# FoX q/k RMS-norm head sums moved from fp32 matmuls to float32r high/low pairs, with new split buffers and a partly unrolled vector loop

A Trainium2 kernel in raw Bass, reviewed for correctness before it was run.

## The reference

~~~python
import math
import jax
import jax.numpy as jnp
from jax import lax
import numpy as np
D_MODEL = 1024
BATCH = 1
SEQ = 512
DEPTH = 2
N_META = 16
RMS_EPS = 1e-6
GN_EPS = 64e-5
RWKV_HEADS = 12
RWKV_HEAD_DIM = 64
RWKV_DIM = RWKV_HEADS * RWKV_HEAD_DIM
DECAY_LORA = 64
AAA_LORA = 64
GATE_LORA = 128
RWKV_COLS = 3 * RWKV_DIM + DECAY_LORA + AAA_LORA + GATE_LORA
S5_DIM = D_MODEL - RWKV_DIM
S5_GROUP = 16
S5_GROUPS = S5_DIM // S5_GROUP
S5_STATE = 64
EVEN_IN = RWKV_COLS + S5_DIM
FOX_HEADS = 16
FOX_HEAD_DIM = D_MODEL // FOX_HEADS
ODD_IN = 3 * D_MODEL + FOX_HEADS
Q_BLOCK = 128
D_FF = 2816
CONV_WIDTH = 3
N_EVEN = (DEPTH + 1) // 2
N_ODD = DEPTH // 2
kernel_name = 'hybrid_rwkv7_s5_fox_convffn'
def rms_norm(x, gain):
    xf = x.astype(jnp.float32)
    y = xf * lax.rsqrt(jnp.mean(xf * xf, axis=-1, keepdims=True) + RMS_EPS)
    return (y * gain.astype(jnp.float32)).astype(x.dtype)
def token_shift(p, mu):
    prev = jnp.pad(p, ((0, 0), (1, 0), (0, 0)))[:, :-1]
    return p + (prev - p) * mu
def rwkv7_step(state, inp):
    r_t, w_t, k_t, v_t, kk_t, ka_t = inp
    sa = jnp.einsum('bhvk,bhk->bhv', state, -kk_t)
    state = (state * w_t[:, :, None, :] + sa[..., None] * ka_t[:, :, None, :]
             + v_t[..., None] * k_t[:, :, None, :])
    return state, jnp.einsum('bhvk,bhk->bhv', state, r_t)
def rwkv7_mix(p, mu, w0, w2, a0, a2, g2, k_k, k_a, r_k, ln_w, ln_b):
    bsz, length, _ = p.shape
    hd = (bsz, length, RWKV_HEADS, RWKV_HEAD_DIM)
    p = token_shift(p.astype(jnp.float32), mu)
    splits = [RWKV_DIM, 2 * RWKV_DIM, 3 * RWKV_DIM, 3 * RWKV_DIM + DECAY_LORA,
              3 * RWKV_DIM + DECAY_LORA + AAA_LORA]
    r, k, v, wd, ad, gd = jnp.split(p, splits, axis=-1)
    w = -jax.nn.softplus(-(w0 + jnp.tanh(wd) @ w2)) - 0.5
    decay = jnp.exp(-jnp.exp(w))
    a = jax.nn.sigmoid(a0 + ad @ a2)
    g = jax.nn.sigmoid(gd) @ g2
    kk = (k * k_k).reshape(hd)
    kk = kk / jnp.maximum(jnp.sqrt(jnp.sum(kk * kk, axis=-1, keepdims=True)), 1e-12)
    k = k * (1.0 + (a - 1.0) * k_a)
    r, k, v, decay, a = [t.reshape(hd) for t in (r, k, v, decay, a)]
    xs = tuple(jnp.moveaxis(t, 1, 0) for t in (r, decay, k, v, kk, kk * a))
    state0 = jnp.zeros((bsz, RWKV_HEADS, RWKV_HEAD_DIM, RWKV_HEAD_DIM), jnp.float32)
    _, y = lax.scan(rwkv7_step, state0, xs)
    y = jnp.moveaxis(y, 0, 1)
    mean = jnp.mean(y, axis=-1, keepdims=True)
    var = jnp.mean((y - mean) ** 2, axis=-1, keepdims=True)
    y = ((y - mean) * lax.rsqrt(var + GN_EPS) * ln_w.reshape(RWKV_HEADS, RWKV_HEAD_DIM)
         + ln_b.reshape(RWKV_HEADS, RWKV_HEAD_DIM))
    bonus = jnp.sum(r * k * r_k, axis=-1, keepdims=True) * v
    return (y + bonus).reshape(bsz, length, RWKV_DIM) * g
def complex_linear_combine(e1, e2):
    ar1, ai1, br1, bi1 = e1
    ar2, ai2, br2, bi2 = e2
    return (ar2 * ar1 - ai2 * ai1,
            ar2 * ai1 + ai2 * ar1,
            ar2 * br1 - ai2 * bi1 + br2,
            ar2 * bi1 + ai2 * br1 + bi2)
def s5_mix(u, a_re, a_im, log_dt, b_re, b_im, c_re, c_im, d_skip, glu_w, glu_b):
    bsz, length, _ = u.shape
    f32 = jnp.float32
    uf = u.astype(f32)
    ug = uf.reshape(bsz, length, S5_GROUPS, S5_GROUP)
    a_re = a_re.astype(f32)
    a_im = a_im.astype(f32)
    dt = jnp.exp(log_dt.astype(f32))[:, None]
    mag = jnp.exp(a_re * dt)
    lam_re = mag * jnp.cos(a_im * dt)
    lam_im = mag * jnp.sin(a_im * dt)
    den = a_re * a_re + a_im * a_im
    z_re = ((lam_re - 1.0) * a_re + lam_im * a_im) / den
    z_im = (lam_im * a_re - (lam_re - 1.0) * a_im) / den
    bb_re = z_re[..., None] * b_re - z_im[..., None] * b_im
    bb_im = z_re[..., None] * b_im + z_im[..., None] * b_re
    bu_re = jnp.einsum('gnc,blgc->blgn', bb_re, ug)
    bu_im = jnp.einsum('gnc,blgc->blgn', bb_im, ug)
    shape_a = (1, length, S5_GROUPS, S5_STATE)
    elems = (jnp.broadcast_to(lam_re, shape_a), jnp.broadcast_to(lam_im, shape_a), bu_re, bu_im)
    _, _, h_re, h_im = lax.associative_scan(complex_linear_combine, elems, axis=1)
    y = (jnp.einsum('gcn,blgn->blgc', c_re, h_re)
         - jnp.einsum('gcn,blgn->blgc', c_im, h_im)).reshape(bsz, length, S5_DIM)
    y = jax.nn.gelu(y + d_skip * uf)
    return y * jax.nn.sigmoid(y @ glu_w + glu_b)
def fox_mix(p, b_f, q_gain, k_gain):
    bsz, length, _ = p.shape
    hd = (bsz, length, FOX_HEADS, FOX_HEAD_DIM)
    q, k, v, f_pre = jnp.split(p.astype(jnp.float32), [D_MODEL, 2 * D_MODEL, 3 * D_MODEL], axis=-1)
    q = rms_norm(q.reshape(hd), q_gain)
    k = rms_norm(k.reshape(hd), k_gain)
    v = v.reshape(hd)
    log_f = jax.nn.log_sigmoid(f_pre + b_f)
    cum = jnp.transpose(jnp.cumsum(log_f, axis=1), (0, 2, 1))
    q, k, v = [jnp.transpose(t, (0, 2, 1, 3)) for t in (q, k, v)]
    scale = FOX_HEAD_DIM ** -0.5
    n_blocks = (length - N_META) // Q_BLOCK
    bounds = [(0, N_META)] + [(N_META + i * Q_BLOCK, N_META + (i + 1) * Q_BLOCK)
                              for i in range(n_blocks)]
    outs = []
    for s0, s1 in bounds:
        logits = (jnp.einsum('bhqd,bhkd->bhqk', q[:, :, s0:s1], k[:, :, :s1]) * scale
                  + cum[:, :, s0:s1, None] - cum[:, :, None, :s1])
        causal = jnp.arange(s1)[None, :] <= jnp.arange(s0, s1)[:, None]
        probs = jax.nn.softmax(jnp.where(causal, logits, -jnp.inf), axis=-1)
        outs.append(jnp.einsum('bhqk,bhkd->bhqd', probs, v[:, :, :s1]))
    o = jnp.concatenate(outs, axis=2)
    return jnp.transpose(o, (0, 2, 1, 3)).reshape(bsz, length, D_MODEL)
def conv_gated_mlp(x, w_up, conv_w, conv_b, w_down):
    h = x @ w_up
    h = lax.conv_general_dilated(h, conv_w[:, None, :].astype(h.dtype), (1,),
                                 [(CONV_WIDTH - 1, 0)],
                                 dimension_numbers=('NWC', 'WIO', 'NWC'),
                                 feature_group_count=2 * D_FF) + conv_b
    gate, val = jnp.split(h, 2, axis=-1)
    return (jax.nn.silu(gate) * val) @ w_down
def setup_inputs(seed: int = 0) -> dict:
    key = jax.random.key(seed)
    ks = iter(jax.random.split(key, 40))
    f32 = jnp.float32
    def nrm(shape, scale):
        return scale * jax.random.normal(next(ks), shape, f32)
    n_lin = jnp.arange(RWKV_DIM, dtype=f32) / (RWKV_DIM - 1)
    w0_base = -6.5 + 5.0 * n_lin ** 0.85
    a_im_base = jnp.pi * jnp.arange(S5_STATE, dtype=f32)
    return {
        'x': nrm((BATCH, SEQ, D_MODEL), 1.0),
        'meta_tokens': nrm((N_META, D_MODEL), 1.0),
        'mix_norm': 1.0 + nrm((DEPTH, D_MODEL), 0.02),
        'ffn_norm': 1.0 + nrm((DEPTH, D_MODEL), 0.02),
        'even_w_in': nrm((N_EVEN, D_MODEL, EVEN_IN), D_MODEL ** -0.5),
        'even_w_out': nrm((N_EVEN, D_MODEL, D_MODEL), D_MODEL ** -0.5),
        'rwkv_mu': jax.random.uniform(next(ks), (N_EVEN, RWKV_COLS), f32),
        'rwkv_w0': w0_base[None] + nrm((N_EVEN, RWKV_DIM), 0.1),
        'rwkv_w2': nrm((N_EVEN, DECAY_LORA, RWKV_DIM), 0.1 * DECAY_LORA ** -0.5),
        'rwkv_a0': nrm((N_EVEN, RWKV_DIM), 0.1),
        'rwkv_a2': nrm((N_EVEN, AAA_LORA, RWKV_DIM), AAA_LORA ** -0.5),
        'rwkv_g2': nrm((N_EVEN, GATE_LORA, RWKV_DIM), GATE_LORA ** -0.5),
        'rwkv_k_k': 0.85 + nrm((N_EVEN, RWKV_DIM), 0.02),
        'rwkv_k_a': 1.0 + nrm((N_EVEN, RWKV_DIM), 0.02),
        'rwkv_r_k': nrm((N_EVEN, RWKV_HEADS, RWKV_HEAD_DIM), 0.1),
        'rwkv_ln_w': 1.0 + nrm((N_EVEN, RWKV_DIM), 0.02),
        'rwkv_ln_b': nrm((N_EVEN, RWKV_DIM), 0.02),
        's5_a_re': -0.5 + nrm((N_EVEN, S5_GROUPS, S5_STATE), 0.01),
        's5_a_im': a_im_base[None, None] + nrm((N_EVEN, S5_GROUPS, S5_STATE), 0.01),
        's5_log_dt': jax.random.uniform(next(ks), (N_EVEN, S5_GROUPS), f32,
                                        minval=math.log(1e-3), maxval=math.log(1e-1)),
        's5_b_re': nrm((N_EVEN, S5_GROUPS, S5_STATE, S5_GROUP), (2 * S5_GROUP) ** -0.5),
        's5_b_im': nrm((N_EVEN, S5_GROUPS, S5_STATE, S5_GROUP), (2 * S5_GROUP) ** -0.5),
        's5_c_re': nrm((N_EVEN, S5_GROUPS, S5_GROUP, S5_STATE), S5_STATE ** -0.5),
        's5_c_im': nrm((N_EVEN, S5_GROUPS, S5_GROUP, S5_STATE), S5_STATE ** -0.5),
        's5_d': nrm((N_EVEN, S5_DIM), 1.0),
        's5_glu_w': nrm((N_EVEN, S5_DIM, S5_DIM), S5_DIM ** -0.5),
        's5_glu_b': nrm((N_EVEN, S5_DIM), 0.02),
        'odd_w_in': nrm((N_ODD, D_MODEL, ODD_IN), D_MODEL ** -0.5),
        'odd_w_out': nrm((N_ODD, D_MODEL, D_MODEL), D_MODEL ** -0.5),
        'fox_b_f': jnp.linspace(1.0, 6.0, FOX_HEADS, dtype=f32)[None] + nrm((N_ODD, FOX_HEADS), 0.1),
        'fox_q_gain': 1.0 + nrm((N_ODD, FOX_HEAD_DIM), 0.02),
        'fox_k_gain': 1.0 + nrm((N_ODD, FOX_HEAD_DIM), 0.02),
        'ffn_w_up': nrm((DEPTH, D_MODEL, 2 * D_FF), D_MODEL ** -0.5),
        'ffn_conv_w': nrm((DEPTH, CONV_WIDTH, 2 * D_FF), CONV_WIDTH ** -0.5),
        'ffn_conv_b': nrm((DEPTH, 2 * D_FF), 0.02),
        'ffn_w_down': nrm((DEPTH, D_FF, D_MODEL), D_FF ** -0.5),
    }
def reference(x, meta_tokens, mix_norm, ffn_norm, even_w_in, even_w_out, rwkv_mu, rwkv_w0,
              rwkv_w2, rwkv_a0, rwkv_a2, rwkv_g2, rwkv_k_k, rwkv_k_a, rwkv_r_k, rwkv_ln_w,
              rwkv_ln_b, s5_a_re, s5_a_im, s5_log_dt, s5_b_re, s5_b_im, s5_c_re, s5_c_im, s5_d,
              s5_glu_w, s5_glu_b, odd_w_in, odd_w_out, fox_b_f, fox_q_gain, fox_k_gain,
              ffn_w_up, ffn_conv_w, ffn_conv_b, ffn_w_down):
    bsz = x.shape[0]
    meta = jnp.broadcast_to(meta_tokens[None].astype(x.dtype), (bsz, N_META, D_MODEL))
    h = jnp.concatenate([meta, x], axis=1)
    for layer in range(DEPTH):
        i = layer // 2
        hn = rms_norm(h, mix_norm[layer])
        if layer % 2 == 0:
            p = hn @ even_w_in[i]
            a_out = rwkv7_mix(p[..., :RWKV_COLS], rwkv_mu[i], rwkv_w0[i], rwkv_w2[i],
                              rwkv_a0[i], rwkv_a2[i], rwkv_g2[i], rwkv_k_k[i], rwkv_k_a[i],
                              rwkv_r_k[i], rwkv_ln_w[i], rwkv_ln_b[i])
            b_out = s5_mix(p[..., RWKV_COLS:], s5_a_re[i], s5_a_im[i], s5_log_dt[i],
                           s5_b_re[i], s5_b_im[i], s5_c_re[i], s5_c_im[i], s5_d[i],
                           s5_glu_w[i], s5_glu_b[i])
            mix = jnp.concatenate([a_out, b_out], axis=-1) @ even_w_out[i]
        else:
            p = hn @ odd_w_in[i]
            mix = fox_mix(p, fox_b_f[i], fox_q_gain[i], fox_k_gain[i]) @ odd_w_out[i]
        h = h + mix.astype(h.dtype)
        ffn = conv_gated_mlp(rms_norm(h, ffn_norm[layer]), ffn_w_up[layer], ffn_conv_w[layer],
                             ffn_conv_b[layer], ffn_w_down[layer])
        h = h + ffn.astype(h.dtype)
    return h[:, N_META:]
_drawn_inputs = setup_inputs
def setup_inputs(seed=0):
    import zlib
    import numpy as np
    out = dict(_drawn_inputs(seed))
    spreads = {}
    factors = {'ffn_norm': 2.989,
     'rwkv_w2': 8.0,
     'rwkv_a0': 2.915,
     'rwkv_k_k': 6.699,
     'rwkv_k_a': 4.829,
     'rwkv_ln_w': 5.679,
     'rwkv_ln_b': 5.338,
     's5_a_re': 64.0,
     's5_a_im': 25.928,
     's5_log_dt': 26.88,
     's5_b_re': 36.472,
     's5_b_im': 36.264,
     's5_c_re': 37.632,
     's5_c_im': 35.472,
     's5_glu_b': 34.697,
     'fox_q_gain': 8.0,
     'fox_k_gain': 23.94,
     'ffn_conv_b': 2.911}
    for name, (base, spread) in spreads.items():
        noise = np.random.default_rng([zlib.crc32(name.encode()), seed]).standard_normal(out[name].shape)
        drawn = base * np.exp(spread * noise) if base else spread * noise
        out[name] = jnp.asarray(drawn.astype(out[name].dtype))
    for name, factor in factors.items():
        out[name] = (out[name] * factor).astype(out[name].dtype)
    return out
~~~

## The kernel before

This version passed the check below.

Parts that the change does not touch are left out, as marked.

~~~python
from contextlib import ExitStack
import math
import concourse.bass as bass
from concourse import mybir
F32 = mybir.dt.float32
F32R = mybir.dt.float32r
ALU = mybir.AluOpType
ACT = mybir.ActivationFunctionType
AXX = mybir.AxisListType.X
ds = bass.ds
P = 128
D_MODEL = 1024
KD = D_MODEL // P
SEQ = 512
N_META = 16
T = SEQ + N_META
HT = T // 2
D_FF = 2816
KF = D_FF // P
RWKV_DIM = 768
PAIRS = RWKV_DIM // P
LORA = 64
S5_TILES = 2
N_STATE_TILES = 8
C = 64
CHUNKS = -(-T // C)
TP = CHUNKS * C
SHORT_LEVELS = max(1, (T - (CHUNKS - 1) * C - 1).bit_length() - 1)
LEVELS = 5
# ... lines 30 to 32 left out
HEADS = (slice(0, 64), slice(64, 128))
FOX_PAIRS = 8
TILES = [(0, N_META)] + [(t, t + P) for t in range(N_META, T, P)]
NQ = len(TILES)
FOX_TILES = 8 * NQ
BUFS = 3
RMS_EPS = 1e-6
GN_EPS = 64e-5
DECAY = math.exp(-0.5)
LN_SHIFT = 2.0 ** 30
MASKED = 2.0 ** 100
PC_MIX, PC_FFN, PC_MU, PC_W0, PC_A0, PC_KK, PC_KA, PC_RK, PC_LNW, PC_LNB, PC_SD, PC_GLB, PC_ARE, PC_AIM = (
    0, 16, 32, 52, 58, 64, 70, 76, 82, 88, 94, 96, 98, 106)
PC_CONV = 114
CONV_COLS = 4 * 2 * KF
N_PRM = PC_CONV + 2 * CONV_COLS
N_PRM_ROWS = 16
N_CONV_LOADS = 9
GEMMS = [("in0", 22, KD, 22), ("out0", 8, KD, 8), ("up0", 2 * KF, KD, 2 * KF), ("down0", 16, KF // 2, 8),
# ... lines 52 to 63 left out
def decoder_trunk(nc, a, out, stages=("mix0", "ffn0", "fox", "ffn1")):
    at = plan(stages)
    ctx = ExitStack()
    with ctx:
        base = [16512]
        END = 229368
        used_to = [0]
        def put(name, shape, dt, offset):
            n = 4
            for d in shape[1:]:
# ... lines 74 to 77 left out
        def row(start):
            pos = [start]
            def place(name, *shape, dt=F32):
                n = 4
                for d in shape:
# ... lines 83 to 89 left out
        H = keep("H", KD, T)
        PRM = keep("PRM", N_PRM)
        IDENT = keep("IDENT", P)
        BONES = keep("BONES", P)
        BONES64 = keep("BONES64", P)
        ONES = keep("ONES", P)
        EPS = keep("EPS", 4)
        GAINS = keep("GAINS", 2)
        MAG = keep("MAG", N_STATE_TILES)
        MAG4 = keep("MAG4", N_STATE_TILES)
        LAM = keep("LAM", 2, N_STATE_TILES)
        MASKE = keep("MASKE", 2, 2)
        POW = keep("POW", N_STATE_TILES, 10, 2)
        PCH = keep("PCH", PAIRS, CHUNKS)
        RAW = keep("RAW", 2, KF // 2, P)
        wpos = keep.pos[0]
        WHI = keep("WHI", 2, KF // 2, P, dt=F32R)
        WLO = keep("WLO", 2, KF // 2, P, dt=F32R)
        wend = keep.pos[0]
        hpos = keep.pos[0]
        XNH = keep("XNH", KD, T, dt=F32R)
        XNL = keep("XNL", KD, T, dt=F32R)
# ... lines 112 to 114 left out
        YNH = z("YNH", KD, T, dt=F32R)
        YNL = z("YNL", KD, T, dt=F32R)
        z = row(zpos)
        XIN = z("XIN", 5, D_MODEL)
        PRAW = z("PRAW", 6, P)
# ... lines 120 to 123 left out
        MLP = []
        for l, start in enumerate((hpos, zpos)):
            z = row(start)
            MLP.append([z(f"GH{l}", KF, T, dt=F32R), z(f"GL{l}", KF, T, dt=F32R), z(f"CP{l}", 2, T + 2),
                        z(f"CA{l}", 2, T), z(f"SG{l}", T), z(f"GT{l}", T)])
            assert z.pos[0] <= (ypos - 16 * T, END - 4 * T - 32)[l]
        RST0 = put("RST0", [P, 1, T], F32, zpos + 109568)
        SQS = {"in0": SQ0, "up0": SQ1, "in1": SQ1, "up1": SQ1}
        RSTS = {"in0": RST0, "up0": RST1, "in1": RST1, "up1": RST0}
        GAIN = {"in0": PC_MIX, "up0": PC_FFN, "in1": PC_MIX + KD, "up1": PC_FFN + KD}
        z = row(zpos)
        ALL = z("ALL", 38, TP)
        RKV, KK, AA, SIG = ALL[:, 0:20, :], ALL[:, 20:26, :], ALL[:, 26:32, :], ALL[:, 32:38, :]
        r6 = z.pos[0]
        CS = z("CS", PAIRS, TP)
        PP = z("PP", PAIRS, CHUNKS, C + 1)
        UIN = z("UIN", S5_TILES, T)
        tail = z.pos[0]
        BBM0 = z("BBM0", 2, 2 * P)
        UIN4 = UIN[:, :, :].rearrange("p s (b l) -> p s l b", l=S5_L)
        PB = put("PB", [P, 2, T + 1], F32, r6)
        DT = put("DT", [P, 2, T], F32, r6 + 2 * (T + 1) * 4 + 24)
        z = row(r6 + 9216)
        BBM1 = z("BBM1", 3, 2, 2 * P)
        BR = z("BR", 2, N_STATE_TILES, 16)
        BB = z("BB", 2, 2, N_STATE_TILES, 16)
        BT = z("BT", 2, N_STATE_TILES, 16)
        S5V = z("S5V", 16, N_STATE_TILES)
        CRAW = z("CRAW", 2, 2, 2, C)
        assert z.pos[0] <= tail - 4 * S5_TILES * T
        z = row(wpos)
        CPW = z("CPW", S5_L + 1, 2, 2 * P)
        AT = z("AT", 2, PAIRS, C)
        XB = z("XB", 2, 2, 2, G3, C)
        NG = z("NG", PAIRS, C)
        LVL = z("LVL", LEVELS, C)
        assert z.pos[0] <= wend
        rpos = wpos - 4 * 2 * (KF // 2) * P
        z = row(rpos)
        WBC = z("WBC", 2 * S5_L * S5_TILES, P)
        M1T = z("M1T", C)
        MU2 = z("MU2", P)
        MQ = z("MQ", 2, C)
        ID64 = z("ID64", C)
        assert z.pos[0] <= wpos
        z = row(r6)
        MQA = z("MQA", 2, PAIRS, 2, 2, C)
        BKV = z("BKV", 2, PAIRS, 3, C)
        TM = z("TM", PAIRS, C)
        SA = z("SA", PAIRS, C)
        SS0 = z("SS0", PAIRS, C)
        assert z.pos[0] <= tail - 4 * S5_TILES * T
        z = row(hpos)
        W2A2 = z("W2A2", 2, RWKV_DIM)
        RESET = z("RESET", TP)
        BOTH = z("BOTH", P)
        FULL = z("FULL", P)
        U = z("U", 2, N_STATE_TILES, S5_NB + 1)
        FC = z("FC", 2, N_STATE_TILES, S5_NB)
        FT = z("FT", 2, 4, S5_NB)
        KT1 = z("KT1", S5_L, P)
        assert z.pos[0] <= zpos
        KT = [put("KT0", [P, S5_L, P], F32, zpos + 18 * 4 * TP), KT1]
        OM = put("OM", [P, PAIRS], F32, zpos + 19 * 4 * TP + 4 * T)
        z = row(r6)
        RS6 = z("RS6", PAIRS, T)
        PT2 = z("PT2", 2, T)
        GLS = z("GLS", 2, T)
        G2 = z("G2", RWKV_DIM)
        GLW = z("GLW", 2, 2 * P)
        assert z.pos[0] <= tail - 4 * S5_TILES * T
        z = row(zpos)
        ZNH = z("ZNH", KD, T, dt=F32R)
        ZNL = z("ZNL", KD, T, dt=F32R)
        assert z.pos[0] <= zpos + 18 * 4 * TP
        fox0 = hpos
        z = row(fox0)
        QKV = z("QKV", 24, T)
        FRS = z("FRS", 16, T)
        CUM = z("CUM", 3, T)
        FSQ = z("FSQ", 2, T)
        VS = z("VS", FOX_PAIRS, NQ, P)
        CM = z("CM", P)
        CMR = z("CMR", P, dt=F32R)
        IDR = z("IDR", P, dt=F32R)
        MX = z("MX", NQ, 2)
        MT = z("MT", 2)
        SM = z("SM", NQ, 2)
        RC = z("RC", NQ, 2)
        assert z.pos[0] <= ypos - 16 * T + 4 * 3 * T
        z = row(fox0 + 16 * 4 * T)
        PTT = z("PTT", 2, NQ, T)
        SS = z("SS", BUFS, 2, T)
        PR = z("PR", BUFS, 2, T)
        CB0 = z("CB0", 2, T)
        assert z.pos[0] <= fox0 + 40 * 4 * T
        z = row(fox0 + 106112)
        WF = z("WF", KD, 16)
        WFH = z("WFH", KD, 16, dt=F32R)
        WFL = z("WFL", KD, 16, dt=F32R)
        BF = z("BF", 1)
        CB = put("CB", [P, 2, FOX_PAIRS, T], F32, ypos)
        OUTB = put("OUTB", [P, 4, D_MODEL], F32, zpos)
        BK = ctx.enter_context(nc.psum_tensor("BK", [P, 8, 512], F32))
        cum_dram = nc.dram_tensor("cum_dram", [16, T], F32, kind="Internal").ap()
        sems = {}
        def S(name):
            if name not in sems:
                sems[name] = ctx.enter_context(nc.semaphore(name))
            return sems[name]
        def some(count):
            return not isinstance(count, int) or count > 0
        class Order:
            def __init__(self, eng, name):
# ... lines 238 to 241 left out
            def settle(self):
                if some(self.at):
                    self.eng.wait_ge(S(self.name), self.at)
        def rounds(eng, n, body, first=False, last=True):
            lo, hi = (1 if first else 0), (n - 1 if last else n)
            if first:
                body(0)
            if hi > lo:
                with eng.Fori(lo, hi) as i:
                    body(i)
            if last:
                body(n - 1)
        def bk(lo, n):
            return BK[:, lo:lo + n, 0:HT]
        def halves(ap):
            return ap.rearrange("p (a b) -> p a b", a=2)
        tokens = {"out1": (12, 258, 2), "up1": (12, 258, 2), "down1": (N_META, SEQ, 1)}
        def pieces(g):
            t0, w, n = tokens.get(g, (0, HT, 2))
            return [slice(t0 + w * h, t0 + w * h + w) for h in range(n)]
        def kept(g, ap):
            t0, _, n = tokens.get(g, (0, HT, 2))
            ap = ap[:, :, t0:]
            return ap.rearrange("p o (a b) -> p (o a) b", a=n)
        def banks(g, lo):
            _, w, n = tokens.get(g, (0, HT, 2))
            return BK[:, lo:lo + n, 0:w]
        w_src = {
# ... lines 270 to 554 left out
        def _(pe):
            def mm(o, l, r, start=True, stop=True, check=False):
                return pe.matmul(o, l, r, start=start, stop=stop, skip_group_check=check)
            def own_wait():
# ... lines 559 to 564 left out
            def products_of(g, s, k, k0, slot, start, stop):
# ... lines 566 to 570 left out
                return last
            def unit(g, i, s, group, slot, start, stop, tiles=False):
                u0, _, _, kn = at[g]
                k0 = s * kn if g.startswith("down") else 0
# ... lines 575 to 639 left out
            if "mix0" in stages:
# ... lines 641 to 841 left out
                def mean(m):
                    if some(m - 1):
                        pe.wait_ge(S("gn_d"), m - 1)
                    for h in range(2):
                        x = mm(BK[:, 4 + 2 * (m % 2) + h, 0:HT], BONES64[:, :], KK[:, m, h * HT:h * HT + HT])
                    x.then_inc(S("gn_mean"), 1)
                def variance(m):
# ... lines 849 to 851 left out
                    for h in range(2):
                        x = mm(BK[:, 2 * (m % 2) + h, 0:HT], BONES64[:, :], AA[:, m, h * HT:h * HT + HT])
                    x.then_inc(S("gn_var"), 1)
                def gate(m):
# ... lines 856 to 861 left out
                    for h in range(2):
                        x = mm(BK[:, 6 - 4 * (m % 2) + h, 0:HT], G2[:, P * m:P * m + P], RKV[:, 19, h * HT:h * HT + HT])
                    x.then_inc(S("gate_mm"), 1)
                def states_out(t):
                    for tau in range(S5_L):
                        o = lambda r: BK[r, 4 - 4 * t + tau // 2, S5_NB * (tau % 2):S5_NB * (tau % 2) + S5_NB]
                        for sigma in range(tau + 1):
                            mm(o(slice(0, P)), KT[t][:, tau - sigma, :], UIN4[:, t, sigma, :], sigma == 0, False, check=True)
                        for i in range(2):
                            for q in range(4):
                                h = slice(32 * q, 32 * q + 32)
                                x = mm(o(h), CPW[:, tau + 1, i, P * t + 32 * q:P * t + 32 * q + 32],
                                       U[:, i, 4 * t + q, 0:S5_NB], False, i == 1, check=True)
                    x.then_inc(S("s5_ymm"), 1)
                for m in range(3):
# ... lines 877 to 880 left out
                        mean(m + 3)
                pe.wait_ge(S("post_in"), 16 * 2)
                gate(0)
                gate(1)
                pe.wait_ge(S("s5_out"), 1)
                pe.wait_ge(S("gn_d"), PAIRS)
                states_out(0)
                states_out(1)
                gate(2)
                gate(3)
                pe.wait_ge(S("s5_gelu"), 2)
                for t in range(2):
                    if t:
                        pe.wait_ge(S("glu_sg"), 1)
                    for h in range(2):
                        for k in range(2):
                            x = mm(BK[:, 4 + h, 0:HT], GLW[:, k, P * t:P * t + P], UIN[:, k, h * HT:h * HT + HT],
                                   k == 0, k == 1)
                    x.then_inc(S("glu_mm"), 1)
                    if t == 0:
                        gate(4)
                gate(5)
                pe.wait_ge(S("s5_y"), 2)
                gemm("out0")
            if "ffn0" in stages:
                gemm("up0")
                gemm("down0")
            if "fox" in stages:
                q0 = at["in1"][1]
                def qk_sum(u, b):
                    pe.wait_ge(S("fx_sq"), u + 1)
                    if some(u - 1):
                        pe.wait_ge(S("fx_ln"), u - 1)
                    for h in range(2):
                        x = mm(BK[:, b + h, 0:HT], BONES64[:, :], FSQ[:, (b - 4) // 2, h * HT:h * HT + HT])
                    x.then_inc(S("fx_sum"), 1)
                def projections(i, sums=True):
                    for s in range(2):
                        unit("in1", i, s, q0 + 2 * i + s, s, True, True)
                        if sums:
                            qk_sum(2 * i - 2 + s, 4 + 2 * s)
                first_units("in1")
                pe.wait_ge(S("wf_lo"), 1)
                for h in range(2):
                    n = 0
                    for k in range(KD):
                        for w, x_part in ((WFH, YNH), (WFH, YNL), (WFL, YNH)):
                            x = mm(BK[0:16, 4 + h, 0:HT], w[:, k, :], x_part[:, k, h * HT:h * HT + HT],
                                   n == 0, n == 3 * KD - 1)
                            n += 1
                x.then_inc(S("f_mm"), 1)
                pe.wait_ge(S("f_rd"), 1)
                def values(i):
                    pe.wait_ge(S("ps_free"), q0 + 16 + i + 1)
                    if i > 1:
                        pe.wait_ge(S("fx_vs"), i - 1)
                    else:
                        pe.wait_ge(S("fx_ln"), 16)
                    b = 4 + 2 * (i % 2)
                    for k, (lo, n) in enumerate(TILES):
                        o = BK[:, b, P * (k - 1):P * k] if k else BK[0:N_META, b + 1, 0:P]
                        x = pe.transpose(o, QKV[:, 16 + i, lo:n], IDENT[:, :])
                    x.then_inc(S("fx_vt"), 1)
                projections(1)
                with pe.Fori(2, 9) as i:
                    projections(i)
                for i in range(9, 12):
# ... lines 948 to 955 left out
                def scores(t):
                    i, j = divmod(t, NQ)
                    if t >= 2:
                        pe.wait_ge(S("fx_mx"), 2 * (t - 2) + 2)
                    if j == NQ - 1 and i:
                        pe.wait_ge(S("x_lo"), x_ready["out1"] - KD + i)
                    b = 2 * (t % 2)
# ... lines 963 to 965 left out
                    for e, h in enumerate(HEADS):
                        mm(BK[0:w, b + e, 0:m], QKV[h, i, lo:n], QKV[h, 8 + i, 0:m], True, False)
                    if n > m:
                        for e, h in enumerate(HEADS):
                            mm(BK[0:w, 6 + e, 496:496 + n - m], QKV[h, i, lo:n], QKV[h, 8 + i, m:n], True, False)
                    one, mask = (IDR, CMR) if j else (IDENT, CM)
                    for e in range(2):
                        x = mm(BK[0:w, b + e, lo:m], one[:, 0:w], mask[:, 0:m - lo], False, True)
                    if n > m:
                        for e in range(2):
                            x = mm(BK[0:w, 6 + e, 496:496 + n - m], one[:, 0:w], mask[:, m - lo:w], False, True)
                    x.then_inc(S("fx_s"), 1)
                def turn(t):
# ... lines 979 to 1041 left out
        def _(act):
# ... lines 1043 to 1047 left out
            def split(g, i, s):
# ... lines 1049 to 1051 left out
                if some(u - 1):
                    act.wait_ge(S("w_used"), u - 1)
                fn(WHI[:, s, 0:k, :], RAW[:, s, 0:k, :], ACT.Copy).then_inc(S("w_hi"), 1)
            def own_wait():
                act.sem_inc(S("own_wait"), 1)
# ... lines 1057 to 1115 left out
            def up(l):
# ... lines 1117 to 1120 left out
                GH, _, CP, CA, SG, GT = MLP[l]
# ... lines 1122 to 1134 left out
                def high_part(i):
                    act.wait_ge(S("mlp_mul"), mc + i + 1)
                    fn(GH[:, ds(i, 1), t], GT[:, t].unsqueeze(1), ACT.Copy).then_inc(S("mlp_hi"), 1)
                def body(i):
                    if some(i):
# ... lines 1140 to 1162 left out
            if "mix0" in stages:
# ... lines 1164 to 1221 left out
                cols = lambda b, lo: BK[:, b, C * lo:C * lo + G3 * C].rearrange("p (q t) -> p q t", t=C)
                def first(c, g):
                    act.wait_ge(S(f"x_mm{g}"), (LEVELS + 1) * c + 1)
                    fn(XB[:, c % 2, g, 0, :, :], cols(3 + 2 * g, 0), ACT.Copy).then_inc(S(f"x_up{g}"), 1)
                def corrected(c, n, g, last):
                    act.wait_ge(S(f"x_mm{g}"), (LEVELS + 1) * c + n + 2)
                    if last:
                        fn(XB[:, c % 2, g, 1, :, :], cols(3 + 2 * g, G3), ACT.Copy, scale=-1.0).then_inc(S(f"x_up{g}"), 1)
                    else:
                        fn(XB[:, c % 2, g].rearrange("p a q t -> p (a q t)"), BK[:, 3 + 2 * g, 0:2 * G3 * C], ACT.Copy,
                           scale=-1.0).then_inc(S(f"x_up{g}"), 1)
                def removed(c):
                    for g in range(2):
                        act.wait_ge(S(f"rec_mm{g}"), 3 * c + 1)
                        fn(NG[:, G3 * g:G3 * g + G3, :], cols(6 + g, 0), ACT.Copy, scale=-1.0).then_inc(S(f"rec_cp{g}"), 1)
                def solved(c):
                    for g in range(2):
                        act.wait_ge(S(f"rec_mm{g}"), 3 * c + 2)
                        fn(SA[:, G3 * g:G3 * g + G3, :], cols(6 + g, G3), ACT.Copy).then_inc(S(f"rec_cp{g}"), 1)
                def stepped(c, g):
                    act.wait_ge(S(f"rec_mm{g}"), 3 * c + 3)
                    fn(KK[:, G3 * g:G3 * g + G3, C * c:C * c + C], cols(6 + g, G3), ACT.Copy).then_inc(S(f"rec_cp{g}"), 1)
                act.wait_ge(S("tilde"), 1)
                act.wait_ge(S("chunk_init"), 1)
# ... lines 1246 to 1250 left out
                for c in range(CHUNKS):
# ... lines 1252 to 1264 left out
                    if not short:
                        taken(c + 1, PAIRS - 1)
                        first(c + 1, 0)
                    removed(c)
                    if not short:
                        first(c + 1, 1)
                solved(CHUNKS - 1)
                for g in range(2):
# ... lines 1273 to 1288 left out
                def mixed(k):
                    act.wait_ge(S("mx"), k + 1)
                    fn(ZNH[:, k, :], PT2[:, k % 2, :], ACT.Copy).then_inc(S("mx_hi"), 1)
                mixed(0)
                mixed(1)
# ... lines 1294 to 1308 left out
                inverse_norms("up0")
                up(0)
                down("down0")
            if "fox" in stages:
                split("in1", 0, 1)
                inverse_norms("in1")
                def inverse_rms(i):
                    for s in range(2):
                        act.wait_ge(S("fx_sum"), 2 * i + s + 1)
                        fn(FRS[:, ds(2 * i + s, 1), :].rearrange("p o (a b) -> p (o a) b", a=2), bk(4 + 2 * s, 2),
                           ACT.Ln, bias=EPS[:, 0:1]).then_inc(S("fx_ln"), 1)
                    act.wait_ge(S("fx_ln"), 2 * i + 2)
                    own_wait()
                    fn(FRS[:, ds(2 * i, 2), :], FRS[:, ds(2 * i, 2), :], ACT.Exp, scale=-0.5).then_inc(S("fx_rs"), 1)
                def body(i, squares=True, sums=True, more=True):
                    for s in range(2):
                        u = 2 * i + s
                        if s == 0:
                            if some(i):
                                split("in1", i, 1)
                            if sums:
                                inverse_rms(i - 2)
                        elif more:
                            split("in1", i + 1, 0)
                        if squares:
                            act.wait_ge(S("ps_free"), at["in1"][1] + u + 1)
                            if some(u - 1):
                                act.wait_ge(S("fx_sum"), u - 1)
                            own_wait()
                            fn(FSQ[:, s:s + 1, :], QKV[:, ds(u, 1), :], ACT.Square).then_inc(S("fx_sq"), 1)
                act.wait_ge(S("wf_in"), 32)
                fn(WFH[:, :, :], WF[:, :, :], ACT.Copy).then_inc(S("wf_hi"), 1)
                body(0, sums=False)
                body(1, sums=False)
                act.wait_ge(S("f_rd"), 2)
                fn(CUM[0:16, 1, :], CUM[0:16, 1, :], ACT.Exp, scale=-1.0).then_inc(S("f_act"), 1)
                act.wait_ge(S("f_act"), 1)
                fn(CUM[0:16, 1, :], CUM[0:16, 1, :], ACT.Ln, bias=ONES[0:16, 0:1]).then_inc(S("f_act"), 1)
                with act.Fori(2, 8) as i:
                    body(i)
                def values(i):
                    act.wait_ge(S("fx_vt"), i + 1)
                    b = 4 + 2 * (i % 2)
                    fn(VS[:, i, 1:NQ, :], BK[:, b, :].rearrange("p (k t) -> p k t", t=P), ACT.Copy)
                    fn(VS[0:N_META, i, 0, :], BK[0:N_META, b + 1, 0:P], ACT.Copy).then_inc(S("fx_vs"), 1)
                act.wait_ge(S("fx_const"), 1)
                fn(CMR[:, :], CM[:, :], ACT.Copy).then_inc(S("fx_const"), 1)
                fn(IDR[:, :], IDENT[:, :], ACT.Copy).then_inc(S("fx_const"), 1)
                body(8, squares=False)
                body(9, squares=False)
                split("in1", 10, 1)
                split("in1", 11, 0)
                values(0)
                values(1)
                split("in1", 11, 1)
                values(2)
                values(3)
                split("out1", 0, 0)
                for i in range(4, 8):
                    values(i)
                def exps(t):
# ... lines 1370 to 1378 left out
                def out_pt(t):
# ... lines 1380 to 1382 left out
                    w = n - lo
                    if j == 0 and i:
                        act.wait_ge(S("fx_o"), i)
                    if j:
                        fn(PTT[:, :, 1:j + 1, lo:n], BK[:, 4:6, 0:P * j].rearrange("p e (k t) -> p e k t", t=P), ACT.Copy)
                    meta = BK[0:N_META, 4:6, 512 - P:512 - P + w] if j < NQ - 1 else BK[0:N_META, 6:8, HT:HT + P]
                    fn(PTT[0:N_META, :, 0, lo:n], meta, ACT.Copy).then_inc(S("fx_pt"), 1)
                def out(i):
                    act.wait_ge(S("fx_o"), i + 1)
                    fn(halves(YNH[:, i, :]), bk(6, 2), ACT.Copy).then_inc(S("ot_hi"), 1)
                exps(0)
                for t in range(FOX_TILES):
                    i, j = divmod(t, NQ)
                    if t + 1 < FOX_TILES:
                        exps(t + 1)
                    if j == 0 and i:
                        out(i - 1)
                    out_pt(t)
# ... lines 1401 to 1407 left out
            for i in range(1, 8, 2):
                act.wait_ge(S("o_t"), i + 1)
                act.wait_ge(S("o_cp"), i)
                fn(OUTB[:, i // 2, 512:1024], BK[:, 5, :], ACT.Copy).then_inc(S("o_cp"), 1)
        @block.vector
        def _(ve):
# ... lines 1414 to 1426 left out
            def split(g, i, s):
                u0, _, _, k = at[g]
                ve.wait_ge(S("w_hi"), u0 + 2 * i + s + 1)
                tt(WLO[:, s, 0:k, :], RAW[:, s, 0:k, :], f32(WHI[:, s, 0:k, :]), ALU.subtract).then_inc(S("w_lo"), 1)
            def x_low(g, k):
                n = norm_of[g]
# ... lines 1433 to 1435 left out
                stt(xl[:, ds(k, 1), t], H[:, ds(k, 1), t], PRM[:, ds(GAIN[g] + k, 1)], f32(xh[:, ds(k, 1), t]),
                    ALU.mult, ALU.subtract).then_inc(S("x_lo"), 1)
            def added(g, k, slot):
                ve.wait_ge(S("sq"), KD * norm_of[g] + k + 1)
# ... lines 1440 to 1465 left out
            def residual(g):
                u0, _, units, _ = at[g]
                h0 = h_ready[g] - KD
                if g.startswith("down"):
                    def body(ii, last=False):
                        for r in range(2):
                            i = 2 * ii + r
# ... lines 1473 to 1497 left out
            def up(l):
# ... lines 1499 to 1501 left out
                GH, GL, CP, CA, SG, GT = MLP[l]
# ... lines 1503 to 1526 left out
                def low_part(i):
                    ve.wait_ge(S("mlp_hi"), mc + i + 1)
                    gm = GH[:, ds(i, 1), t]
                    tt(GL[:, ds(i, 1), t], GT[:, t].unsqueeze(1), f32(gm), ALU.subtract).then_inc(S("x_lo"), 1)
                def body(i):
                    if some(i):
# ... lines 1533 to 1570 left out
            if "mix0" in stages:
# ... lines 1572 to 1580 left out
                def use(i, s):
# ... lines 1582 to 1585 left out
                    ve.wait_ge(S("ps_free"), u + 1)
                    tt(DT[:, s, :], PB[:, s, 0:T], PB[:, s, 1:T + 1], ALU.subtract).then_inc(S("diff"), 1)
                    ve.wait_ge(S("diff"), u + 1)
                    stt(RKV[:, ds(u, 1), 0:T], DT[:, s, :].unsqueeze(1), PRM[:, ds(PC_MU + u, 1)],
# ... lines 1590 to 1744 left out
                def products(c, p):
# ... lines 1746 to 1748 left out
                    tt(MQA[:, c % 2, p], BK[:, p % 2, 0:4 * C].rearrange("p (a b t) -> p a b t", a=2, b=2),
                       MQ[:, :, :].unsqueeze(1).to_broadcast([P, 2, 2, C]), ALU.mult).then_inc(S("ph_dve"), 1)
                def first(c, g):
                    q = slice(G3 * g, G3 * g + G3)
                    ve.wait_ge(S("ph_dve"), PAIRS * c + G3 * (g + 1))
# ... lines 1754 to 1772 left out
                for c in range(CHUNKS):
# ... lines 1774 to 1776 left out
                    for n in range(levels):
# ... lines 1778 to 1781 left out
                        for p in ahead.get(n, ()):
                            products(c + 1, p)
                            if p == G3 - 1:
                                first(c + 1, 0)
                    if not short:
                        products(c + 1, PAIRS - 1)
                        first(c + 1, 1)
                    if c == 3:
                        ve.wait_ge(S("s5_in"), 1)
# ... lines 1791 to 1796 left out
                for t in range(S5_TILES):
                    for q in range(4):
                        h = slice(32 * q, 32 * q + 32)
                        ve.tensor_copy(KT[t][h, :, h], BK[h, t, 0:P].rearrange("p (d c) -> p d c", c=32))\
                            .then_inc(S("kt_cp"), 1)
                for m in range(PAIRS):
                    ve.wait_ge(S("gn_mean"), m + 1)
                    tt(halves(KK[:, m, 0:T]), halves(KK[:, m, 0:T]), bk(4 + 2 * (m % 2), 2), ALU.subtract)\
                        .then_inc(S("gn_d"), 1)
                def normed_out(m):
# ... lines 1807 to 1832 left out
                def mixed_low(k):
                    ve.wait_ge(S("mx_hi"), k + 1)
                    tt(ZNL[:, k, :], PT2[:, k % 2, :], f32(ZNH[:, k, :]), ALU.subtract).then_inc(S("x_lo"), 1)
                normed_out(0)
                normed_out(1)
                mixed(0)
                mixed(1)
                normed_out(2)
                mixed_low(0)
                mixed_low(1)
                normed_out(3)
                s5_out(0)
                normed_out(4)
                normed_out(5)
                s5_out(1)
                split("out0", 0, 0)
                mixed(2)
                for k in range(2, KD):
                    if k + 1 < KD:
                        mixed(k + 1)
                    mixed_low(k)
                residual("out0")
            if "ffn0" in stages:
                up(0)
                residual("down0")
            if "fox" in stages:
                split("in1", 0, 1)
                ve.wait_ge(S("wf_hi"), 1)
                tt(WFL[:, :, :], WF[:, :, :], f32(WFH[:, :, :]), ALU.subtract).then_inc(S("wf_lo"), 1)
                def projected(i, s):
                    scaled("in1", QKV[:, ds(2 * i + s, 1), :], 2 * i + s, s)
                projected(0, 0)
                split("in1", 1, 0)
                projected(0, 1)
                split("in1", 1, 1)
                ve.wait_ge(S("f_mm"), 1)
                step(tt(halves(CUM[0:16, 0, :]), BK[0:16, 4:6, 0:HT], halves(RST1[0:16, 0, :]), ALU.mult))
                ts(CUM[0:16, 0, :], CUM[0:16, 0, :], BF[0:16, 0:1], None, ALU.add).then_inc(S("f_rd"), 1)
                ve.wait_ge(S("f_rd"), 1)
                step(ts(CUM[0:16, 1, :], CUM[0:16, 0, :], -1.0, None, ALU.mult))
                tt(CUM[0:16, 1, :], CUM[0:16, 1, :], CUM[0:16, 0, :], ALU.max).then_inc(S("f_rd"), 1)
                step(ts(CUM[0:16, 2, :], CUM[0:16, 0, :], 0.0, None, ALU.min))
                projected(1, 0)
                split("in1", 2, 0)
                projected(1, 1)
                ve.wait_ge(S("f_act"), 2)
                step(tt(CUM[0:16, 1, :], CUM[0:16, 2, :], CUM[0:16, 1, :], ALU.subtract))
                nc.vector.tensor_tensor_scan(CUM[0:16, 0, :], ONES[0:16, 0:1].to_broadcast([16, T]), CUM[0:16, 1, :],
                                             0.0, ALU.mult, ALU.add).then_inc(S("cum"), 1)
                ve.wait_ge(S("gain_in"), 64)
                step(ts(GAINS[:, 0:1], GAINS[:, 0:1], -0.125, None, ALU.mult))
                def operands(p, c):
                    ve.wait_ge(S("fx_rs"), p + 1)
                    for s in range(2):
                        q = QKV[:, ds(2 * p + s, 1), :]
                        stt(q, q, GAINS[:, c:c + 1], FRS[:, ds(2 * p + s, 1), :], ALU.mult, ALU.mult).then_inc(S("fx_k"), 1)
                def body(i):
                    split("in1", i, 1)
                    projected(i, 0)
                    split("in1", i + 1, 0)
                    projected(i, 1)
                body(2)
                for c in range(2):
                    with ve.Fori(3 + 4 * c, 7 + 4 * c) as i:
                        body(i)
                        operands(i - 3, c)
                split("in1", 11, 1)
                projected(11, 0)
                projected(11, 1)
                split("out1", 0, 0)
                ve.wait_ge(S("fx_k"), 16)
                def bias(i, e):
                    return CB[:, e, i, :] if i else CB0[:, e, :]
                def maxima(t):
                    i, j = divmod(t, NQ)
                    lo, n = TILES[j]
                    w = n - lo
                    m = min(n, 512)
                    b = 2 * (t % 2)
                    if j == 0:
                        ve.wait_ge(S(("cb0_in", "cb1_in", "cb_in")[min(i, 2)]), 16 if i < 2 else 16 * (FOX_PAIRS - 2))
                    ve.wait_ge(S("fx_s"), t + 1)
                    if t >= BUFS:
                        ve.wait_ge(S("fx_e"), 2 * (t - BUFS) + 2)
                    if n > m:
                        for e in range(2):
                            od.done(nc.vector.tensor_tensor_reduce(
                                out=SS[0:w, t % BUFS, e, m:n], in0=BK[0:w, 6 + e, 496:496 + n - m], in1=bias(i, e)[0:w, m:n],
                                scale=1.0, scalar=MASKED, op0=ALU.add, op1=ALU.min, accum_out=MT[0:w, e:e + 1]))
                        od.settle()
                    for e in range(2):
                        nc.vector.tensor_tensor_reduce(
                            out=SS[0:w, t % BUFS, e, 0:m], in0=BK[0:w, b + e, 0:m], in1=bias(i, e)[0:w, 0:m],
                            scale=1.0, scalar=MT[0:w, e:e + 1] if n > m else MASKED, op0=ALU.add, op1=ALU.min,
                            accum_out=MX[0:w, j, e:e + 1]).then_inc(S("fx_mx"), 1)
                def weights(t):
# ... lines 1929 to 1936 left out
                def low(i):
                    ve.wait_ge(S("ot_hi"), i + 1)
                    tt(halves(YNL[:, i, :]), bk(6, 2), halves(f32(YNH[:, i, :])), ALU.subtract).then_inc(S("x_lo"), 1)
                maxima(0)
                for t in range(FOX_TILES):
# ... lines 1942 to 1944 left out
                    weights(t)
                    if j == 1 and i:
                        low(i - 1)
                low(FOX_PAIRS - 1)
# ... lines 1949 to 1957 left out
_INS = ['x', 'meta_tokens', 'mix_norm', 'ffn_norm', 'even_w_in', 'even_w_out', 'rwkv_mu', 'rwkv_w0', 'rwkv_w2',
# ... lines 1959 to 1962 left out
_OUTS = [((1, SEQ, D_MODEL), 'float32')]
def kernel(**inputs):
    import numpy as _np
    import concourse.bacc as _bacc
    from concourse import mybir as _mybir
    from concourse.bass_utils import run_bass_kernel_spmd as _run
    nc = _bacc.Bacc("TRN2", target_bir_lowering=False, num_devices=1)
    arrays, args = {}, {}
    for name in _INS:
        a = _np.ascontiguousarray(inputs[name])
        arrays[f"in_{name}_dram"] = a
        args[name] = nc.dram_tensor(f"in_{name}_dram", a.shape, _mybir.dt.from_np(a.dtype), kind="ExternalInput").ap()
    shape, dtype = _OUTS[0]
    o = nc.dram_tensor("out_0_dram", shape, _mybir.dt.from_np(_np.dtype(dtype)), kind="ExternalOutput").ap()
# ... lines 1977 to 1980 left out
~~~

## The change

The per-head sums of squares for the q and k RMS norms are taken on the TensorEngine in float32r instead of fp32. ScalarE squares a projection into `FSQ` and rounds it to `FSH`. VectorE writes the remainder to `FSL`, and PE accumulates both against a float32r copy of the block-ones matrix. The two split buffers use the end of `VS`, which is not filled until the sums are finished, so only the ones copy needs new space. The last four trips of the vector loop are unrolled so that the remainders stop after unit 15.

~~~diff
--- before.py
+++ after.py
@@ -202,9 +202,12 @@
         FRS = z("FRS", 16, T)
         CUM = z("CUM", 3, T)
         FSQ = z("FSQ", 2, T)
         VS = z("VS", FOX_PAIRS, NQ, P)
+        FSH = put("FSH", [P, 2, T], F32R, z.pos[0] - 16 * T)
+        FSL = put("FSL", [P, 2, T], F32R, z.pos[0] - 8 * T)
         CM = z("CM", P)
+        BONES64R = z("BONES64R", P, dt=F32R)
         CMR = z("CMR", P, dt=F32R)
         IDR = z("IDR", P, dt=F32R)
         MX = z("MX", NQ, 2)
         MT = z("MT", 2)
@@ -907,13 +910,16 @@
                 gemm("down0")
             if "fox" in stages:
                 q0 = at["in1"][1]
                 def qk_sum(u, b):
-                    pe.wait_ge(S("fx_sq"), u + 1)
+                    pe.wait_ge(S("fx_sl"), u + 1)
                     if some(u - 1):
                         pe.wait_ge(S("fx_ln"), u - 1)
+                    s = (b - 4) // 2
                     for h in range(2):
-                        x = mm(BK[:, b + h, 0:HT], BONES64[:, :], FSQ[:, (b - 4) // 2, h * HT:h * HT + HT])
+                        c = slice(h * HT, h * HT + HT)
+                        mm(BK[:, b + h, 0:HT], BONES64R[:, :], FSH[:, s, c], True, False)
+                        x = mm(BK[:, b + h, 0:HT], BONES64R[:, :], FSL[:, s, c], False, True)
                     x.then_inc(S("fx_sum"), 1)
                 def projections(i, sums=True):
                     for s in range(2):
                         unit("in1", i, s, q0 + 2 * i + s, s, True, True)
@@ -1335,8 +1341,12 @@
                             if some(u - 1):
                                 act.wait_ge(S("fx_sum"), u - 1)
                             own_wait()
                             fn(FSQ[:, s:s + 1, :], QKV[:, ds(u, 1), :], ACT.Square).then_inc(S("fx_sq"), 1)
+                            if isinstance(i, int) and u == 0:
+                                fn(BONES64R[:, :], BONES64[:, :], ACT.Copy)
+                            act.wait_ge(S("fx_sq"), u + 1)
+                            fn(FSH[:, s, :], FSQ[:, s, :], ACT.Copy).then_inc(S("fx_sh"), 1)
                 act.wait_ge(S("wf_in"), 32)
                 fn(WFH[:, :, :], WF[:, :, :], ACT.Copy).then_inc(S("wf_hi"), 1)
                 body(0, sums=False)
                 body(1, sums=False)
@@ -1860,12 +1870,17 @@
                 ve.wait_ge(S("wf_hi"), 1)
                 tt(WFL[:, :, :], WF[:, :, :], f32(WFH[:, :, :]), ALU.subtract).then_inc(S("wf_lo"), 1)
                 def projected(i, s):
                     scaled("in1", QKV[:, ds(2 * i + s, 1), :], 2 * i + s, s)
+                def square_low(u, s):
+                    ve.wait_ge(S("fx_sh"), u + 1)
+                    tt(FSL[:, s, :], FSQ[:, s, :], f32(FSH[:, s, :]), ALU.subtract).then_inc(S("fx_sl"), 1)
                 projected(0, 0)
                 split("in1", 1, 0)
+                square_low(0, 0)
                 projected(0, 1)
                 split("in1", 1, 1)
+                square_low(1, 1)
                 ve.wait_ge(S("f_mm"), 1)
                 step(tt(halves(CUM[0:16, 0, :]), BK[0:16, 4:6, 0:HT], halves(RST1[0:16, 0, :]), ALU.mult))
                 ts(CUM[0:16, 0, :], CUM[0:16, 0, :], BF[0:16, 0:1], None, ALU.add).then_inc(S("f_rd"), 1)
                 ve.wait_ge(S("f_rd"), 1)
@@ -1873,8 +1888,9 @@
                 tt(CUM[0:16, 1, :], CUM[0:16, 1, :], CUM[0:16, 0, :], ALU.max).then_inc(S("f_rd"), 1)
                 step(ts(CUM[0:16, 2, :], CUM[0:16, 0, :], 0.0, None, ALU.min))
                 projected(1, 0)
                 split("in1", 2, 0)
+                square_low(2, 0)
                 projected(1, 1)
                 ve.wait_ge(S("f_act"), 2)
                 step(tt(CUM[0:16, 1, :], CUM[0:16, 2, :], CUM[0:16, 1, :], ALU.subtract))
                 nc.vector.tensor_tensor_scan(CUM[0:16, 0, :], ONES[0:16, 0:1].to_broadcast([16, T]), CUM[0:16, 1, :],
@@ -1885,18 +1901,24 @@
                     ve.wait_ge(S("fx_rs"), p + 1)
                     for s in range(2):
                         q = QKV[:, ds(2 * p + s, 1), :]
                         stt(q, q, GAINS[:, c:c + 1], FRS[:, ds(2 * p + s, 1), :], ALU.mult, ALU.mult).then_inc(S("fx_k"), 1)
-                def body(i):
+                def body(i, first=True, second=True):
                     split("in1", i, 1)
+                    if first:
+                        square_low(2 * i - 1, 1)
                     projected(i, 0)
                     split("in1", i + 1, 0)
+                    if second:
+                        square_low(2 * i, 0)
                     projected(i, 1)
                 body(2)
-                for c in range(2):
-                    with ve.Fori(3 + 4 * c, 7 + 4 * c) as i:
-                        body(i)
-                        operands(i - 3, c)
+                with ve.Fori(3, 7) as i:
+                    body(i)
+                    operands(i - 3, 0)
+                for i in range(7, 11):
+                    body(i, first=i < 9, second=i < 8)
+                    operands(i - 3, 1)
                 split("in1", 11, 1)
                 projected(11, 0)
                 projected(11, 1)
                 split("out1", 0, 0)
~~~

## The check

The check is the build for the chip, then a run in the instruction-level simulator with its race detector on. The run must end, and the outputs must be finite and agree with the reference within bounds. The ways it can end:

A. it passes
B. a data race: two accesses to the same memory (SBUF, PSUM or DRAM) that nothing orders, a PSUM bank conflict among them
C. a semaphore race: a wait that different increments can meet, or an increment or clear that is not ordered with a wait and can change what the wait sees
D. deadlock or hang: instructions wait on each other for ever, whether the build finds the cycle, the simulator stops, or the run times out
E. NaN or inf turns up in an output or on the way
F. wrong values: finite, but they differ from the reference by more than the check allows
G. a read of memory that was never written or still holds another tile's data, or an access out of bounds
H. the build refuses the kernel: no space, an operand or instruction that the hardware rules do not allow, or a check of the builder such as low-precision accumulation
I. the chip stops the program with an error

## The review, before the run

**Placement of the new buffers (least trusted).** Offsets here are relative to `fox0`, with T = 528 and NQ = 5.

- `QKV` takes 50688 bytes, `FRS` 33792, `CUM` 6336 and `FSQ` 4224, so `VS` starts at 95040. `VS` takes 20480 and ends at 115520.
- `put("FSH", ..., z.pos[0] - 16 * T)` gives FSH [107072, 111296) and FSL [111296, 115520). Slot 0 of FSH is [107072, 109184).
- `z = row(fox0 + 106112)` places WF at [106112, 106624), WFH at [106624, 107136), WFL at [107136, 107648) and BF at 107648.

All sizes before these points are multiples of 64, so ordinary padding does not move them. FSH slot 0 therefore covers the last 64 bytes of WFH, all of WFL, and BF. The old layout could keep WF inside `VS` because `values` runs much later. FSH is written at unit 0.

**What orders that write.** ScalarE writes `FSH[:, 0, :]` in `body(0, sums=False)`. Before it come `wf_in`, `ps_free` for unit 0 and its own `fx_sq`. `ps_free` comes from VectorE's `projected(0, 0)`, which of PE's `in1` work needs only unit 0.

PE reads `WFH` and `WFL` in the forget-gate matmuls after `first_units("in1")` and `wf_lo`, and signals `f_mm` at their end. VectorE reads `BF[0:16, 0:1]` after `f_mm`. ScalarE's first wait that follows either of these is `act.wait_ge(S("f_rd"), 2)`, after `body(1)`.

Nothing makes the unit 0 write of FSH wait for the 48 gate matmuls or for the bias read. VectorE's write of WFL is ordered, because it precedes `projected(0, 0)` in that queue. The PE and BF reads are not. Squares of q could also replace the gate's low weights and bias, so values would suffer too, but the unordered access should be reported first.

**Reuse of FSQ, FSH and FSL by parity.** This is safe. For unit u ScalarE waits `fx_sum >= u - 1`, so PE has finished u-2. PE itself waited `fx_sl`, so VectorE had finished reading FSQ and FSH for u-2.

**Counts.** `fx_sq` and `fx_sh` reach 16: four from bodies 0 and 1, twelve from `Fori(2, 8)`. `square_low` runs for 0, 1, 2, then 3 and 4 in `body(2)`, 5 to 12 in `Fori(3, 7)`, 13 and 14 at i=7, and 15 at i=8. That is 16 in all. `qk_sum` covers 0 to 15 through `projections(8)`.

**Deadlock.** `square_low(2i-1)` sits before `projected(i, 0)`, and its square comes from ScalarE's body i-1. `square_low(2i)` follows `split(i+1, 0)`, whose high half ScalarE issues after FSH of 2i. PE needs `fx_sl` only after it has issued the unit that VectorE is waiting for. No cycle was found.

**VS filled later.** FSH and FSL cover part of `VS[:, 4]` onward. `values(4)` runs after `inverse_rms(7)`, which waits `fx_sum` 16. Safe.

**BONES64R.** It is written on ScalarE before FSH of unit 0. PE reaches it through `fx_sh` and then `fx_sl`. The untagged copy before a tagged one is the pattern `values` already uses. Safe.

**Space.** The row grows by 512 bytes to about 117.8 KB, and the assert against `ypos - 4T` leaves about 3 KB if the Y buffers end near `END`.

**PSUM and operands.** Each half is an uninterrupted start/stop pair in its own bank, 264 columns wide. The float32r operands are written by Copy and subtract, as WHI and WLO are.

**Numerics.** The high and low parts together keep nearly all of fp32, so the sums are accurate if their inputs survive.

Chances: A 7%, B 80%, C 2%, D 2%, E 1%, F 5%, G 1%, H 2%, I 0%.

Forecast: B.

## The result

The version failed with a data race.

~~~text
RaceCondition: Single-core race (core 0)
READ(WFL_154) without proper synchronization with prior op WRITE(FSH_138) which is Activation instruction #527, but this READ is only synchronized with Activation instructions through #524.
Prior Instruction I-9358 : ACT Activation wait:S[fx_sq]>=1 out=[dt.float32r@FSH_138_set:[[1056, 128], [1, 528]]] in=[dt.float32@FSQ_136_set:[[1056, 128], [1, 528]], 0, 1, 0] func=ActivationFunctionType.Copy  update:S[fx_sh]++1
Current Instruction I-6061 :  PE Matmult out=[dt.float32@BK_set+2048:[[4096, 16], [1, 264]]] in=[dt.float32r@YNH_68_set:[[4224, 128], [1, 264]], dt.float32r@WFL_154_set:[[128, 128], [1, 16]]] start_tensor_calc=False stop_tensor_calc=False tile_size=(128, 32) tile_position=(0, 0) 
~~~

## The repair

A later version passed the same check. Against the failing version:

~~~diff
--- before.py
+++ after.py
@@ -197,20 +197,20 @@
         ZNL = z("ZNL", KD, T, dt=F32R)
         assert z.pos[0] <= zpos + 18 * 4 * TP
         fox0 = hpos
         z = row(fox0)
         QKV = z("QKV", 24, T)
         FRS = z("FRS", 16, T)
         CUM = z("CUM", 3, T)
         FSQ = z("FSQ", 2, T)
         VS = z("VS", FOX_PAIRS, NQ, P)
-        FSH = put("FSH", [P, 2, T], F32R, z.pos[0] - 16 * T)
-        FSL = put("FSL", [P, 2, T], F32R, z.pos[0] - 8 * T)
+        FSH = put("FSH", [P, 2, T], F32R, z.pos[0] - 4 * FOX_PAIRS * NQ * P)
+        FSL = put("FSL", [P, 2, T], F32R, z.pos[0] - 4 * FOX_PAIRS * NQ * P + 8 * T)
         CM = z("CM", P)
         BONES64R = z("BONES64R", P, dt=F32R)
         CMR = z("CMR", P, dt=F32R)
         IDR = z("IDR", P, dt=F32R)
         MX = z("MX", NQ, 2)
         MT = z("MT", 2)
         SM = z("SM", NQ, 2)
         RC = z("RC", NQ, 2)
         assert z.pos[0] <= ypos - 16 * T + 4 * 3 * T
~~~

## Why

**The overlap.** Two placements meet in the same bytes. Offsets are relative to `fox0`, with T = 528 and NQ = 5, in bytes per partition. They assume the placer adds no padding; its code is left out.

- `QKV` 50688, `FRS` 33792, `CUM` 6336 and `FSQ` 4224 put `VS` at [95040, 115520).
- `put("FSH", [P, 2, T], F32R, z.pos[0] - 16 * T)` gives FSH [107072, 111296). Slot 0 is [107072, 109184). FSL is [111296, 115520).
- `z = row(fox0 + 106112)` gives WF [106112, 106624), WFH [106624, 107136), WFL [107136, 107648) and BF at 107648.

FSH slot 0 covers the last 64 bytes of WFH (its k = 7), all of WFL, and BF. The end of `VS` was free of `VS` data at this time, but not free of the forget-gate tensors.

**How the message comes about.** The write is `fn(FSH[:, s, :], FSQ[:, s, :], ACT.Copy)` with `wait:S[fx_sq]>=1`, which is unit 0. From the `wf_in` wait on, ScalarE waits before it for `wf_in`, `ps_free` and its own `fx_sq`, and calls `own_wait()`, which raises a semaphore of its own. None of these is shown to need a gate matmul.

The reader is PE in the WFH/WFL loop. `BK_set+2048` is bank 4, so h = 0. WFL and YNH print without an offset and start is False, which fits k = 0, n = 2. That slice of WFL is [107136, 107200), elements 16 to 31 of FSH slot 0. PE enters the loop after `first_units("in1")` and `wf_lo`. No wait shown there covers the FSH copy: `fx_sl` is waited on only later, in `qk_sum`. So the read is tied to ScalarE only through #524, and the write is #527.

The message calls the write the prior operation. In that run, then, the write was taken before this read, so PE could read squares in place of its low weights.

**A second damage from the same overlap.** VectorE runs `square_low(0, 0)`, which waits for `fx_sh` at 1, before it reads `BF[0:16, 0:1]`. So the BF read comes after the FSH write by program order. This is not a race. If BF's load has landed by then, the bias is overwritten every time. The load is left out, so whether `wf_in` covers it is not shown.

**The repair.** Only the two `put` lines change. `z.pos[0] - 4 * FOX_PAIRS * NQ * P` is the start of `VS`, so FSH becomes [95040, 99264) and FSL [99264, 103488). FSL ends 2624 bytes below WF. No byte is shared with WF, WFH, WFL or BF, so no ordering against these four is needed. This cures the fault rather than quieting the check.

The buffers now lie over `VS[:, 0]` to part of `VS[:, 3]`. That is safe. `values(0)` on ScalarE comes after `body(9, squares=False)`, whose `inverse_rms(7)` waits for `fx_sum` at 16. By then PE has finished every read of FSH and FSL.

The semaphores `fx_sh` and `fx_sl`, the unrolled VectorE loop, `BONES64R` and the paired matmuls are the same in the passing version, so they did not cause the failure.

**Not settled.** The message does not say which instruction #524 is. It would be the WFH copy if waits and `sem_inc` are not numbered. How far the outputs were off is not shown, because the run stopped at the race.

## On a chip

Yes, this can do harm on a chip: nothing shown orders PE's reads of `WFL` and the end of `WFH` against ScalarE's write, so the forget gate can be computed from squares of q, and `BF` is read after that write by code order. This rests on the code's addresses and waits and on the Trainium skill, "Trainium Architecture — The Big Picture", which says the engines run independently and that unsynchronised access to the same memory is a real hazard. No chip run is shown.

## The review in hindsight

The forecast and the cause were right. The deciding step was to turn both placements into byte ranges and find that "FSH slot 0 therefore covers the last 64 bytes of WFH, all of WFL, and BF". The review then looked for a wait between the gate matmuls and the unit 0 write, and found none. The tool named exactly that pair.

Two statements are flawed, though neither changes the result. The review says of the order against the FSH write "The PE and BF reads are not". For BF that is wrong: `square_low(0, 0)` waits for `fx_sh` before VectorE reaches the BF read, so that read is ordered after the write. It is an ordered overwrite and not a race.

It also says ScalarE's first wait that follows the gate is `act.wait_ge(S("f_rd"), 2)`, "after `body(1)`". An earlier one exists. In `body(1)` at u = 2, ScalarE waits for `fx_sum` at 1, and PE gives that only after its own wait on `f_rd`. Both waits come after the unit 0 write, so the conclusion stands.

## What to carry to other kernels

When a new buffer borrows part of a large one, compute its byte range and compare it with every other placement that covers the same bytes, including rows that start at a literal offset. That the borrowed buffer is idle does not make its bytes idle, because a third tensor may already live there. Then look for a wait that orders the new writer after the last writer and the last reader of that tensor; if there is none, move the buffer to bytes that nobody else uses while it is live, and check the earlier and later users of those bytes in the same way.
